# Start of the expert phase: first weight split moved to GpSimd, first token gather split by token tile and by half, with the semaphores re-counted

A Trainium2 kernel in raw Bass, reviewed for correctness before it was run.

## The reference

~~~python
import math
import jax
import jax.numpy as jnp
from jax import lax
import numpy as np
D_MODEL = 1024
BATCH = 1
SEQ = 256
DEPTH = 2
DEC_BATCH = 8
DEC_SEQ = 4
PAST_LEN = 2048
PAGE_SIZE = 128
N_MIXERS = 2
N_GLA_LAYERS = (DEPTH + 1) // 2
N_MLSTM_LAYERS = DEPTH // 2
N_DENSE_LAYERS = (DEPTH + 1) // 2
N_MOE_LAYERS = DEPTH // 2
QK_W = D_MODEL // 2
V_W = D_MODEL
GLA_HEADS = 4
GLA_DK = QK_W // GLA_HEADS
GLA_DV = V_W // GLA_HEADS
GLA_RANK = 16
GLA_TAU = 16.0
GLA_IN = 2 * QK_W + 2 * V_W + GLA_RANK
MLSTM_HEADS = 8
MLSTM_DK = QK_W // MLSTM_HEADS
MLSTM_DV = V_W // MLSTM_HEADS
GATE_CAP = 15.0
FORGET_BIAS = 3.0
MLSTM_IN = 2 * QK_W + 2 * V_W + 2 * MLSTM_HEADS
CHUNK = 64
D_FF = 2816
N_EXPERTS = 8
TOP_K = 2
D_FF_EXPERT = 3584
EPS = 1e-6
F32 = jnp.float32
kernel_name = 'gla_mlstm_hybrid_moe_decode_step'
def rms_norm(x, g):
    xf = x.astype(F32)
    y = xf * lax.rsqrt(jnp.mean(xf * xf, axis=-1, keepdims=True) + EPS)
    return (y * g.astype(F32)).astype(x.dtype)
def chunk_len(t):
    return math.gcd(t, CHUNK)
def split_chunks(a, L):
    b, t, h, d = a.shape
    return a.reshape(b, t // L, L, h, d).transpose(1, 0, 3, 2, 4)
def split_gate_chunks(a, L):
    b, t, h = a.shape
    return a.reshape(b, t // L, L, h).transpose(1, 0, 3, 2)
def merge_chunks(a):
    nc, b, h, L, d = a.shape
    return a.transpose(1, 0, 3, 2, 4).reshape(b, nc * L, h, d)
def gla_recurrence(q, k, v, log_a, S0):
    L = chunk_len(q.shape[1])
    causal = jnp.tril(jnp.ones((L, L), dtype=bool))
    def step(S, blk):
        qi, ki, vi, gi = blk
        b = jnp.cumsum(gi, axis=2)
        qg = qi * jnp.exp(b)
        kg = ki * jnp.exp(-b)
        A = jnp.where(causal, jnp.einsum('bhtd,bhsd->bhts', qg, kg), 0.0)
        o = jnp.einsum('bhtd,bhdv->bhtv', qg, S) + jnp.einsum('bhts,bhsv->bhtv', A, vi)
        b_end = b[:, :, -1:, :]
        k_end = ki * jnp.exp(b_end - b)
        S_new = jnp.exp(b_end[:, :, 0, :])[..., None] * S + jnp.einsum('bhsd,bhsv->bhdv', k_end, vi)
        return S_new, o
    S_T, o = lax.scan(step, S0, (split_chunks(q, L), split_chunks(k, L),
                                 split_chunks(v, L), split_chunks(log_a, L)))
    return merge_chunks(o), S_T
def mlstm_recurrence(q, k, v, i_pre, log_f, C0, n0, m0):
    L = chunk_len(q.shape[1])
    causal = jnp.tril(jnp.ones((L, L), dtype=bool))
    def step(carry, blk):
        C, n, m = carry
        qi, ki, vi, ii, fi = blk
        F = jnp.cumsum(fi, axis=-1)
        D = jnp.where(causal, F[..., :, None] - F[..., None, :] + ii[..., None, :], -jnp.inf)
        inter = F + m[..., None]
        m_t = jnp.maximum(inter, jnp.max(D, axis=-1))
        w_inter = jnp.exp(inter - m_t)
        S = jnp.einsum('bhtd,bhsd->bhts', qi, ki) * jnp.exp(D - m_t[..., None])
        num = w_inter[..., None] * jnp.einsum('bhtd,bhdv->bhtv', qi, C) + jnp.einsum('bhts,bhsv->bhtv', S, vi)
        den = w_inter * jnp.einsum('bhtd,bhd->bht', qi, n) + jnp.sum(S, axis=-1)
        h = num / jnp.maximum(jnp.abs(den), jnp.exp(-m_t))[..., None]
        m_new = m_t[..., -1]
        w_C = jnp.exp(F[..., -1] + m - m_new)
        k_end = ki * jnp.exp(F[..., -1:] - F + ii - m_new[..., None])[..., None]
        C_new = w_C[..., None, None] * C + jnp.einsum('bhsd,bhsv->bhdv', k_end, vi)
        n_new = w_C[..., None] * n + jnp.sum(k_end, axis=2)
        return (C_new, n_new, m_new), h
    (C_T, n_T, m_T), h = lax.scan(
        step, (C0, n0, m0),
        (split_chunks(q, L), split_chunks(k, L), split_chunks(v, L),
         split_gate_chunks(i_pre, L), split_gate_chunks(log_f, L)))
    return merge_chunks(h), C_T, n_T, m_T
def gla_mixer(x, S0, w_in, w_a2, b_a, g_norm, w_out):
    b, t, _ = x.shape
    q, k, v, r, a_lr = jnp.split(x @ w_in, [QK_W, 2 * QK_W, 2 * QK_W + V_W, 2 * QK_W + 2 * V_W], axis=-1)
    log_a = jax.nn.log_sigmoid((a_lr @ w_a2 + b_a).astype(F32)) / GLA_TAU
    q = q.astype(F32).reshape(b, t, GLA_HEADS, GLA_DK)
    k = k.astype(F32).reshape(b, t, GLA_HEADS, GLA_DK) * GLA_DK ** -0.5
    v = v.astype(F32).reshape(b, t, GLA_HEADS, GLA_DV)
    o, S_T = gla_recurrence(q, k, v, log_a.reshape(b, t, GLA_HEADS, GLA_DK), S0.astype(F32))
    o = rms_norm(o, g_norm).reshape(b, t, V_W).astype(x.dtype)
    y = (jax.nn.silu(r) * o) @ w_out
    return y, S_T.astype(S0.dtype)
def mlstm_mixer(x, C0, n0, m0, w_in, b_gate, g_norm, w_out):
    b, t, _ = x.shape
    q, k, v, o_pre, g_pre = jnp.split(x @ w_in, [QK_W, 2 * QK_W, 2 * QK_W + V_W, 2 * QK_W + 2 * V_W], axis=-1)
    g = GATE_CAP * jnp.tanh((g_pre + b_gate).astype(F32) / GATE_CAP)
    i_pre = g[..., :MLSTM_HEADS]
    log_f = jax.nn.log_sigmoid(g[..., MLSTM_HEADS:])
    q = q.astype(F32).reshape(b, t, MLSTM_HEADS, MLSTM_DK)
    k = k.astype(F32).reshape(b, t, MLSTM_HEADS, MLSTM_DK) * MLSTM_DK ** -0.5
    v = v.astype(F32).reshape(b, t, MLSTM_HEADS, MLSTM_DV)
    h, C_T, n_T, m_T = mlstm_recurrence(q, k, v, i_pre, log_f, C0.astype(F32), n0.astype(F32), m0.astype(F32))
    h = rms_norm(h, g_norm).reshape(b, t, V_W).astype(x.dtype)
    y = (jax.nn.sigmoid(o_pre) * h) @ w_out
    return y, C_T.astype(C0.dtype), n_T.astype(n0.dtype), m_T.astype(m0.dtype)
def swiglu(x, w_gu, w_down):
    g, u = jnp.split(x @ w_gu, 2, axis=-1)
    return (jax.nn.silu(g) * u) @ w_down
def moe_swiglu(x, w_router, b_router, w_gu, w_down):
    probs = jax.nn.softmax((x @ w_router + b_router).astype(F32), axis=-1)
    top_p, top_i = lax.top_k(probs, TOP_K)
    top_p = top_p / jnp.sum(top_p, axis=-1, keepdims=True)
    gates = jnp.sum(jax.nn.one_hot(top_i, N_EXPERTS, dtype=F32) * top_p[..., None], axis=-2)
    y = jnp.zeros_like(x)
    for e in range(N_EXPERTS):
        y = y + (gates[..., e:e + 1] * swiglu(x, w_gu[e], w_down[e]).astype(F32)).astype(x.dtype)
    return y
def trunk(x, gla_S, m_C, m_n, m_m, weights):
    (norm_mix, norm_ffn, norm_final,
     gla_w_in, gla_w_a2, gla_b_a, gla_g_norm, gla_w_out,
     mlstm_w_in, mlstm_b_gate, mlstm_g_norm, mlstm_w_out,
     ffn_w_gu, ffn_w_down,
     moe_w_router, moe_b_router, moe_w_gu, moe_w_down) = weights
    new_S, new_C, new_n, new_m = [], [], [], []
    for i in range(DEPTH):
        j = i // N_MIXERS
        h = rms_norm(x, norm_mix[i])
        if i % N_MIXERS == 0:
            y, S = gla_mixer(h, gla_S[j], gla_w_in[j], gla_w_a2[j], gla_b_a[j], gla_g_norm[j], gla_w_out[j])
            new_S.append(S)
        else:
            y, C, n, m = mlstm_mixer(h, m_C[j], m_n[j], m_m[j], mlstm_w_in[j], mlstm_b_gate[j],
                                     mlstm_g_norm[j], mlstm_w_out[j])
            new_C.append(C)
            new_n.append(n)
            new_m.append(m)
        x = x + y
        h = rms_norm(x, norm_ffn[i])
        jf = i // 2
        if i % 2 == 0:
            x = x + swiglu(h, ffn_w_gu[jf], ffn_w_down[jf])
        else:
            x = x + moe_swiglu(h, moe_w_router[jf], moe_b_router[jf], moe_w_gu[jf], moe_w_down[jf])
    return rms_norm(x, norm_final), jnp.stack(new_S), jnp.stack(new_C), jnp.stack(new_n), jnp.stack(new_m)
def setup_inputs(seed: int = 0) -> dict:
    key = jax.random.key(seed)
    ks = jax.random.split(key, 28)
    def nrm(k, shape, s):
        return jax.random.normal(k, shape, F32) * s
    return {
        'x_prompt': nrm(ks[0], (BATCH, SEQ, D_MODEL), 1.0),
        'x_sample': nrm(ks[1], (DEC_BATCH, DEC_SEQ, D_MODEL), 1.0),
        'state_gla_S': nrm(ks[2], (N_GLA_LAYERS, DEC_BATCH, GLA_HEADS, GLA_DK, GLA_DV), 0.1),
        'state_mlstm_C': nrm(ks[3], (N_MLSTM_LAYERS, DEC_BATCH, MLSTM_HEADS, MLSTM_DK, MLSTM_DV), 0.1),
        'state_mlstm_n': nrm(ks[4], (N_MLSTM_LAYERS, DEC_BATCH, MLSTM_HEADS, MLSTM_DK), 0.1),
        'state_mlstm_m': 2.0 + nrm(ks[5], (N_MLSTM_LAYERS, DEC_BATCH, MLSTM_HEADS), 0.5),
        'norm_mix': 1.0 + nrm(ks[6], (DEPTH, D_MODEL), 0.02),
        'norm_ffn': 1.0 + nrm(ks[7], (DEPTH, D_MODEL), 0.02),
        'norm_final': 1.0 + nrm(ks[8], (D_MODEL,), 0.02),
        'gla_w_in': nrm(ks[9], (N_GLA_LAYERS, D_MODEL, GLA_IN), D_MODEL ** -0.5),
        'gla_w_a2': nrm(ks[10], (N_GLA_LAYERS, GLA_RANK, QK_W), GLA_RANK ** -0.5),
        'gla_b_a': nrm(ks[11], (N_GLA_LAYERS, QK_W), 0.1),
        'gla_g_norm': 1.0 + nrm(ks[12], (N_GLA_LAYERS, GLA_HEADS, GLA_DV), 0.02),
        'gla_w_out': nrm(ks[13], (N_GLA_LAYERS, V_W, D_MODEL), V_W ** -0.5),
        'mlstm_w_in': nrm(ks[14], (N_MLSTM_LAYERS, D_MODEL, MLSTM_IN), D_MODEL ** -0.5),
        'mlstm_b_gate': jnp.concatenate(
            [nrm(ks[15], (N_MLSTM_LAYERS, MLSTM_HEADS), 0.1),
             FORGET_BIAS + nrm(ks[16], (N_MLSTM_LAYERS, MLSTM_HEADS), 0.1)], axis=-1),
        'mlstm_g_norm': 1.0 + nrm(ks[17], (N_MLSTM_LAYERS, MLSTM_HEADS, MLSTM_DV), 0.02),
        'mlstm_w_out': nrm(ks[18], (N_MLSTM_LAYERS, V_W, D_MODEL), V_W ** -0.5),
        'ffn_w_gu': nrm(ks[19], (N_DENSE_LAYERS, D_MODEL, 2 * D_FF), D_MODEL ** -0.5),
        'ffn_w_down': nrm(ks[20], (N_DENSE_LAYERS, D_FF, D_MODEL), D_FF ** -0.5),
        'moe_w_router': nrm(ks[21], (N_MOE_LAYERS, D_MODEL, N_EXPERTS), D_MODEL ** -0.5),
        'moe_b_router': nrm(ks[22], (N_MOE_LAYERS, N_EXPERTS), 0.01),
        'moe_w_gu': nrm(ks[23], (N_MOE_LAYERS, N_EXPERTS, D_MODEL, 2 * D_FF_EXPERT), D_MODEL ** -0.5),
        'moe_w_down': nrm(ks[24], (N_MOE_LAYERS, N_EXPERTS, D_FF_EXPERT, D_MODEL), D_FF_EXPERT ** -0.5),
    }
def reference(x_prompt, x_sample, state_gla_S, state_mlstm_C, state_mlstm_n, state_mlstm_m,
              norm_mix, norm_ffn, norm_final,
              gla_w_in, gla_w_a2, gla_b_a, gla_g_norm, gla_w_out,
              mlstm_w_in, mlstm_b_gate, mlstm_g_norm, mlstm_w_out,
              ffn_w_gu, ffn_w_down,
              moe_w_router, moe_b_router, moe_w_gu, moe_w_down):
    weights = (norm_mix, norm_ffn, norm_final,
               gla_w_in, gla_w_a2, gla_b_a, gla_g_norm, gla_w_out,
               mlstm_w_in, mlstm_b_gate, mlstm_g_norm, mlstm_w_out,
               ffn_w_gu, ffn_w_down,
               moe_w_router, moe_b_router, moe_w_gu, moe_w_down)
    b = x_prompt.shape[0]
    z_S = jnp.zeros((N_GLA_LAYERS, b, GLA_HEADS, GLA_DK, GLA_DV), state_gla_S.dtype)
    z_C = jnp.zeros((N_MLSTM_LAYERS, b, MLSTM_HEADS, MLSTM_DK, MLSTM_DV), state_mlstm_C.dtype)
    z_n = jnp.zeros((N_MLSTM_LAYERS, b, MLSTM_HEADS, MLSTM_DK), state_mlstm_n.dtype)
    z_m = jnp.zeros((N_MLSTM_LAYERS, b, MLSTM_HEADS), state_mlstm_m.dtype)
    y_prompt, S_p, C_p, n_p, m_p = trunk(x_prompt, z_S, z_C, z_n, z_m, weights)
    y_sample, S_s, C_s, n_s, m_s = trunk(x_sample, state_gla_S, state_mlstm_C, state_mlstm_n,
                                         state_mlstm_m, weights)
    return (y_prompt, y_sample, S_p, C_p, n_p, m_p, S_s, C_s, n_s, m_s)
_drawn_inputs = setup_inputs
def setup_inputs(seed=0):
    import zlib
    import numpy as np
    out = dict(_drawn_inputs(seed))
    spreads = {}
    factors = {'norm_final': 8.865, 'mlstm_g_norm': 4.102, 'moe_b_router': 3.401}
    for name, (base, spread) in spreads.items():
        noise = np.random.default_rng([zlib.crc32(name.encode()), seed]).standard_normal(out[name].shape)
        drawn = base * np.exp(spread * noise) if base else spread * noise
        out[name] = jnp.asarray(drawn.astype(out[name].dtype))
    for name, factor in factors.items():
        out[name] = (out[name] * factor).astype(out[name].dtype)
    return out
~~~

## The kernel before

This version passed the check below.

Parts that the change does not touch are left out, as marked.

~~~python
from contextlib import ExitStack
import concourse.bass as bass
from concourse import mybir
F32 = mybir.dt.float32
F32R = mybir.dt.float32r
I32 = mybir.dt.int32
U32 = mybir.dt.uint32
ALU = mybir.AluOpType
ACT = mybir.ActivationFunctionType
AX_X = mybir.AxisListType.X
P = 128
D = 1024
KT = D // P
NP_, NB, NS = 256, 8, 4
NSM = NB * NS
T = NP_ + NSM
L = 128
NC = NP_ // L
TT = 3
TS = [(0, P), (P, P), (NP_, NSM)]
QK = 512
GH, GDV = 4, 256
MH, MDV = 8, 128
RANK = 16
TAU = 16.0
CAPG = 15.0
FF = 2816
NE, FE = 8, 3584
EPS = 1e-6
TINY = 1e-37
CAP = 96
MORE = 5
ITEMS = NE + MORE + 1
SLOT = 2048
COLS = SLOT // KT
RING = 7
EARLY_RING = 4
LATE_ORDER = (6, 4, 5, 2, 3, 0, 1)
SPLIT = 3
HI_SLOTS = 3
N_QK = 2 * QK // COLS
N_QKV = N_QK + D // COLS
FFT = FF // P
FBLK = FF // COLS
DG = [(0, 8), (8, 8), (16, 6)]
N_MIX = 2 * QK // COLS + 2 * D // COLS + D // COLS
N_FFN = 2 * FBLK + (D // COLS) * len(DG)
N_STATIC = 2 * N_MIX + N_FFN
WIDE = 512
STEPS = FE // WIDE
HALF = KT // 2
PER = 6 * STEPS
WORK = 24576
STACK = 3 * NSM
BIG = 1024.0
S_TURN = (6, 7, 0, 1, 2, 5, 3, 4)
S_FIRST = 6
# ... lines 58 to 181 left out
GB, UB, YB, TB, MB = (0, 1), (2, 3), (4, 5), 6, 7
LAST = ((GB[0], 0), (GB[1], 0), (UB[0], 0), (UB[1], 0), (TB, 0), (MB, 1))
GAB = (GB[1], UB[1])
GATE_ROW = 32
LOW_ROW = 32
LOOP_TURNS = {0: 4, 1: 4, 2: 4, 3: 4, 4: 1, 5: 1, 6: STEPS, 7: 1}
ROWS = T + CAP
MANY = 4096
def trunk_kernel(nc, ins, outs):
    uses, static_turns = bank_plan()
    (y_p, y_s, S_p, C_p, n_p, m_p, S_s, C_s, n_s, m_s) = outs
    h_rows = nc.dram_tensor("h_rows", [ROWS, D], F32, kind="Internal").ap()
    x_rows = nc.dram_tensor("x_rows", [ROWS, D], F32, kind="Internal").ap()
    with ExitStack() as ctx:
        def sb(name, shape, dt=F32):
            return ctx.enter_context(nc.sbuf_tensor(name, shape, dt))
        def sem(name):
            return ctx.enter_context(nc.semaphore(name))
        with nc.sbuf_tensor("ring", [P, RING * SLOT], F32) as ring:
# ... lines 201 to 203 left out
        with nc.sbuf_tensor("hT_split", [P, KT * T], F32R) as hT_split:
# ... lines 205 to 207 left out
        psum = [ctx.enter_context(nc.psum_tensor(f"bank{b}", [P, 512], F32)) for b in range(8)]
# ... lines 209 to 271 left out
        with nc.sbuf_tensor("work", [P, WORK], F32) as work_mem:
            work = work_mem
        with nc.sbuf_tensor("work_split", [P, WORK], F32R) as work_split_mem:
# ... lines 275 to 346 left out
        def es(name, shape, dt=F32):
            return expert_mem.enter_context(nc.sbuf_tensor(name, shape, dt))
# ... lines 349 to 446 left out
        dmp_ready = sem("dmp_ready")
        dexp_ready = sem("dexp_ready")
        qw_ready = sem("qw_ready")
        norm_ready = sem("norm_ready")
        n_new_ready = sem("n_new_ready")
        prompt_S_stored = sem("prompt_S_stored")
        prompt_C_stored = sem("prompt_C_stored")
        small_stored = sem("small_stored")
        pad_zero = sem("pad_zero")
        tok_cleared = sem("tok_cleared")
        w_rt_scaled = sem("w_rt_scaled")
        g_loaded = sem("g_loaded")
        hg_ready = sem("hg_ready")
        h_scaled = sem("h_scaled")
        rsq_ready = sem("rsq_ready")
        rmean_ready = sem("rmean_ready")
        rinv_ready = sem("rinv_ready")
        r_ready = sem("r_ready")
        gates_ready = sem("gates_ready")
# ... lines 466 to 492 left out
        N_CONST = 42
        N_FIRST = 5
        N_SMALL = 16 * 8
        N_LATE = 16 * 12
        S_DONE = 16 * S_FIRST
        C_DONE = S_DONE + 32 * NB
        def slot(i):
            s = i % EARLY_RING
            return ring[:, s * SLOT:(s + 1) * SLOT], s
        def expert_slot(j):
            s = LATE_ORDER[j % RING]
            return ring[:, s * SLOT:(s + 1) * SLOT], s
        def loads_before(s):
            return len(range(s, N_STATIC, EARLY_RING)) if s < EARLY_RING else 0
        def full(name):
            b, k = uses[name]
            return bank_full[b], k + 1
# ... lines 510 to 512 left out
        def loop_full(b, k, i):
            return bank_full[b], i * LOOP_TURNS[b] + (static_turns[b] + k + 1)
        def loop_before(b, k, i):
            return bank_free[b], i * LOOP_TURNS[b] + (static_turns[b] + k)
        def mixer_loads(l, w_in, w_out):
# ... lines 518 to 540 left out
        PART_AT, PART_N, PART_BEFORE = (0, N_MIX, N_MIX + N_FFN), (N_QKV, N_FFN, N_QKV), (-1, N_QKV - 1, N_QKV + N_FFN - 1)
        QUARTER = SLOT // 4
# ... lines 543 to 547 left out
        GATE_AT = (N_QKV, N_MIX + N_FFN + N_QKV)
# ... lines 549 to 555 left out
        OUT_AT = (N_MIX - D // COLS, N_STATIC - D // COLS)
# ... lines 557 to 565 left out
        def by_half(ap, a):
            return ap.rearrange("(j a) k v -> a k j v", a=2)[a]
        def split_free(eng, j, i):
            if j == SPLIT - 1:
                eng.wait_ge(bank_full[YB[1]], i + static_turns[YB[1]])
                return
            if j < SPLIT:
# ... lines 573 to 586 left out
        HI_TURNS = STEPS + 2
# ... lines 588 to 667 left out
        def _(gp):
# ... lines 669 to 720 left out
            def normed_low(l):
                gp.wait_ge(*full(("L0lr", "L1g")[l]))
                for kt in range(KT):
                    gp.wait_ge(thi_ready, KT * l + kt + 1)
                    gp.tensor_tensor(th_lo[kt], hT[:, kt, :], th_hi[kt].bitcast(F32), ALU.subtract).then_inc(tlo_ready, 1)
                raw, hi, lo = gate_parts(l, 0)
                gp.wait_ge(gatehi_ready, 4 * l + 1)
                gp.tensor_tensor(lo, raw, hi.bitcast(F32), ALU.subtract).then_inc(gatelo_first, 1)
                gp.wait_ge(gatelo_first, l + 1)
            normed_low(0)
            gp.wait_ge(*full("L0vt7"))
            gp.memset(v3_all[STACK:P, :].bitcast(F32), 0.0).then_inc(p_zero, 1)
            gp.wait_ge(p_zero, 1)
            gp.memset(P0[L // 2:P, :, :, 0:L // 2], 0.0).then_inc(p_zero, 1)
            for b in range(6):
                load_S(b)
            gp.wait_ge(*full("L0o1b"))
            load_S(6)
            gp.wait_ge(p_zero, 2)
# ... lines 740 to 780 left out
            def load_C(b):
                for a in range(2):
                    gp.dma_start(Cs[b][64 * a:64 * a + 64], by_half(ins["state_mlstm_C"][0, b], a))\
                        .then_inc(S_loaded[b], 16)
            gp.wait_ge(*full("Fw7"))
            gp.memset(area(0, MH * T), 0.0).then_inc(qz_zero, 1)
            gp.memset(area(2304, MH * T), 0.0).then_inc(qz_zero, 1)
# ... lines 788 to 790 left out
            normed_low(1)
            gp.wait_ge(*full("L1vt7"))
            gp.memset(v3_all[STACK:P, :].bitcast(F32), 0.0).then_inc(p_zero, 1)
            gp.wait_ge(p_zero, 4)
            for b in range(NB):
                load_C(b)
            gp.wait_ge(*full(f"L1up{NC - 1}b"))
            gp.memset(kb1.bitcast(F32), 0.0).then_inc(p_zero, 1)
            gp.wait_ge(*copied(f"L1up{NC - 1}a"))
# ... lines 800 to 823 left out
            gp.memset(x_acc[:, 2, :], 0.0).then_inc(tok_cleared, 1)
            gp.memset(h_tok[:, 2, :], 0.0).then_inc(tok_cleared, 1)
            gp.iota(gate_token[:, :, 1:2], [[P, TT], [0, 1]], -MANY, 1, **small).then_inc(tok_ready, 1)
            gp.iota(pad_row[:, :], [[0, 1]], T, 1, **small).then_inc(tok_ready, 1)
            gp.memset(turn_mark[:, :], 0.0).then_inc(marked, 1)
            gp.iota(row_now[:, :], [[0, 1]], T, 1).then_inc(tok_ready, 1)
            gp.wait_ge(tok_ready, 3)
            gp.wait_ge(scattered, 16)
            def token_rows(dram, sbuf, done, back=False):
                for tt, (t0, n) in enumerate(TS):
                    a, b = dram[t0:t0 + n, :], sbuf[0:n, tt, :]
                    gp.dma_start(*((b, a) if back else (a, b))).then_inc(done, 16)
            for kt in range(KT):
                gp.wait_ge(*copied(f"Mx{kt}"))
            token_rows(x_rows, x_acc, rows_stored)
            gp.wait_ge(h_scaled, TT)
            token_rows(h_rows, h_tok, rows_stored)
            table_steps = [0]
            def table_step(ins_):
                table_steps[0] += 1
                ins_.then_inc(g_chain, 1)
                gp.wait_ge(g_chain, table_steps[0])
# ... lines 846 to 870 left out
            with gp.Fori(0, n_items) as i:
                gp.wait_ge(*loop_before(MB, 0, i))
                for b in YB:
                    gp.wait_ge(bank_free[b], i + (static_turns[b] + 1))
                gp.wait_ge(marked, i * 2 + 1)
                gp.tensor_tensor(turn_mark[:, :], pad_row[0:1, :], pad_row[0:1, :], ALU.add).then_inc(marked, 1)
                gp.indirect_dma_start(x_rows[:, :], bass.IndirectOffsetOnAxis(ap=row_now[:, :], axis=0), ye, None,
                                      compute_op=ALU.add).then_inc(scattered, 16)
                gp.wait_ge(*loop_before(MB, 1, i))
                gp.wait_ge(marked, i * 2 + 2)
                gp.tensor_tensor(turn_mark[:, :], pad_row[0:1, :], pad_row[0:1, :], ALU.add).then_inc(marked, 1)
# ... lines 882 to 888 left out
        def _(pe):
# ... lines 890 to 895 left out
            def end(mm, name):
                mm.then_inc(bank_full[uses[name][0]], 1)
            pe.wait_ge(const_ready, N_FIRST)
            bk = begin("x0")
# ... lines 900 to 916 left out
            def norm(i, name):
# ... lines 918 to 922 left out
                normed[0] = i // 2
            def rows_of(bk, w, src, c, n, m):
                for kt in range(n):
                    if normed[0] is not None:
# ... lines 927 to 929 left out
                return mm
            def three(out, w_hi_, w_lo_, x_hi, x_lo, first, last):
                pe.matmul(out, w_hi_, x_hi, start=first, stop=False, skip_group_check=True)
                pe.matmul(out, w_hi_, x_lo, start=False, stop=False, skip_group_check=True)
# ... lines 934 to 1414 left out
            pe.matmul(bk[:, 0:TT * NE], before[:, :], chosen[:, :, :], start=True, stop=False, skip_group_check=True)
            for s in range(TT):
                n = TT - s
                mm = pe.matmul(bk[:, (s + 1) * NE:(TT + 1) * NE].rearrange("p (a e) -> p a e", a=n), ones[:, :],
                               chosen[:, s, :].unsqueeze(1).broadcast_to([P, n, NE]), start=False, stop=(s == TT - 1),
                               skip_group_check=True)
            end(mm, "Mrank")
            for n in range(2):
                pe.matmul(psum[uses["Mga1"][0]][:, 0:T], ones[:, :], going[:, :], start=True, stop=True)
            def gather(bank_of):
                for half in range(2):
                    b = bank_of(half)
                    for m in range(4):
                        kt = 4 * half + m
                        for tt in range(TT):
                            mm = pe.matmul(psum[b][:, m * CAP:(m + 1) * CAP], h_tok[:, tt, kt * P:(kt + 1) * P], sel[:, tt, :],
                                           start=(tt == 0), stop=(tt == TT - 1))
                    mm.then_inc(bank_full[b], 1)
            def first_bank(half):
                begin(f"Mga{half}")
                return uses[f"Mga{half}"][0]
            pe.wait_ge(h_scaled, TT)
            pe.wait_ge(sel_ready, 1)
            gather(first_bank)
            def item_rows(out):
                for tt in range(TT):
                    mm = pe.matmul(out[0:CAP, 0:2], sel[:, tt, :], gate_token[:, tt, :], start=(tt == 0), stop=(tt == TT - 1))
                return mm
            pe.wait_ge(gates_ready, 1)
            end(item_rows(begin("Mgt")), "Mgt")
            pe.wait_ge(items_ready, 1)
            n_items = pe.value_load(tab_i[0:1, 15:16], min_val=NE, max_val=NE + MORE)
            def scatter(n, i):
                half, tt = divmod(n, TT)
                b, k = LAST[n]
                pe.wait_ge(ye_lo_ready, half + 1)
                pe.wait_ge(*loop_before(b, k, i))
                cols = slice(half * 512, (half + 1) * 512)
                pe.matmul(psum[b][:, :], selT[:, tt * P:(tt + 1) * P], ye_hi[:, cols], start=True, stop=False, skip_group_check=True)
                pe.matmul(psum[b][:, :], selT[:, tt * P:(tt + 1) * P], ye_lo[:, cols], start=False, stop=True,
                          skip_group_check=True).then_inc(bank_full[b], 1)
            def output_read(i):
                for b in YB:
                    pe.wait_ge(bank_free[b], i + (static_turns[b] + 1))
            pe.wait_ge(pad_zero, 2)
            with pe.Fori(0, n_items) as i:
                def parts(kind, nth, x):
                    at = expert_at[kind, nth, x]
                    pe.wait_ge(wlo_ready, i * PER + (at + 1))
                    k = 2 if kind == "d" else HALF
                    return [w[:, at % SPLIT, :].rearrange("p (k n) -> p k n", k=k) for w in (w_hi, w_lo)]
                def project(kind, nth):
                    b = (GB if kind == "g" else UB)[nth % 2]
                    pe.wait_ge(*loop_before(b, nth // 2, i))
                    for x in range(2):
                        hi, lo = parts(kind, nth, x)
                        for m in range(HALF):
                            kt = x * HALF + m
                            mm = three(psum[b][0:CAP, :], xg_hi[:, kt, :], xg_lo[:, kt, :], hi[:, m, :], lo[:, m, :],
                                       kt == 0, kt == KT - 1)
                        mm.then_inc(*((split_used, 1) if x == 0 else (bank_full[b], 1)))
                def turn_act(nth):
                    pe.wait_ge(*loop_before(UB[nth % 2], nth // 2 + 1, i))
                    pe.wait_ge(*loop_before(TB, nth, i))
                    for f in range(4):
                        mm = pe.transpose(psum[TB][:, f * CAP:(f + 1) * CAP], act[:, f * P:(f + 1) * P], ident[0:CAP, 0:CAP])
                    mm.then_inc(bank_full[TB], 1)
                def down(nth, xs=(0, 1)):
                    pe.wait_ge(*loop_before(TB, nth + 1, i))
                    if nth == 0:
                        output_read(i)
                    for x in xs:
                        hi, lo = parts("d", nth, x)
                        for half in range(2):
# ... lines 1489 to 1494 left out
                            if end_:
                                mm.then_inc(bank_full[YB[half]], 1)
                        if not end_:
                            mm.then_inc(split_used, 1)
                def next_tokens(i):
                    pe.wait_ge(gathered, i * 16 + 16)
                    for half in range(2):
                        b = GAB[half]
                        pe.wait_ge(*loop_before(b, 3, i))
                        for m in range(4):
                            kt = 4 * half + m
                            mm = pe.transpose(psum[b][:, m * CAP:(m + 1) * CAP], xg_tok[:, kt * P:(kt + 1) * P], ident[0:CAP, 0:CAP])
                        mm.then_inc(bank_full[b], 1)
                for b in GAB:
                    pe.wait_ge(*loop_before(b, 0, i))
                project("g", 0)
                project("u", 0)
                for nth in range(1, STEPS):
                    project("g", nth)
                    turn_act(nth - 1)
                    if nth == 3:
                        pe.wait_ge(sel_ready, i + 2)
                        pe.wait_ge(*loop_before(MB, 0, i))
                        item_rows(psum[MB]).then_inc(bank_full[MB], 1)
                    project("u", nth)
                    if nth < STEPS - 1:
                        down(nth - 1)
                next_tokens(i)
                down(STEPS - 2, (0,))
                turn_act(STEPS - 1)
                down(STEPS - 2, (1,))
                down(STEPS - 1)
            pe.wait_ge(last_ready, 1)
            pe.wait_ge(*loop_before(MB, 0, n_items))
            for tt in range(TT):
                mm = pe.transpose(psum[MB][0:CAP, tt * P:(tt + 1) * P], sel[:, tt, :], ident[:, :])
            mm.then_inc(bank_full[MB], 1)
            pe.wait_ge(*loop_before(MB, 1, n_items))
            for n in range(6):
                scatter(n, n_items)
        @block.scalar
        def _(ac):
# ... lines 1537 to 1541 left out
            def take(name):
                b, k = uses[name]
                ac.wait_ge(bank_full[b], k + 1)
                return psum[b]
            def free(ins_, name):
                ins_.then_inc(bank_free[uses[name][0]], 1)
            one, zero = one_col[:, 0:1], one_col[:, 1:2]
            for tt in range(2):
# ... lines 1550 to 1553 left out
            def norm(i, name, source, readers, dst, late=1, between=(), inside={}):
                if readers:
                    ac.wait_ge(*full(readers))
                g0 = [0, 16, 8, 24][i]
                squared = 0
# ... lines 1559 to 1578 left out
            def first_bits(g, n):
                raw, hi, _ = split_parts(g, n)
                i = PART_AT[g] + n
                ac.wait_ge(slot_loaded[i % EARLY_RING], 16 * (i // EARLY_RING + 1))
                if n >= HI_SLOTS:
                    ac.wait_ge(*static_loads[i - HI_SLOTS][1])
                elif g == 1:
                    ac.wait_ge(*full(f"L0w{(1, 3, 7)[n]}"))
                ac.activation(hi, raw, ACT.Copy).then_inc(fhi_ready, 1)
            def gate_bits(l, n):
                raw, hi, _ = gate_parts(l, n)
                i = GATE_AT[l] + n
                ac.wait_ge(slot_loaded[i % EARLY_RING], 16 * (i // EARLY_RING + 1))
                if n >= 2:
                    ac.wait_ge(*full(f"L{l}r{2 * n - 3}"))
                ac.activation(hi, raw, ACT.Copy).then_inc(gatehi_ready, 1)
            def normed_hi(l, kts):
# ... lines 1596 to 1598 left out
            def out_bits(l, n):
                raw, hi, _ = out_parts(l, n)
                i = OUT_AT[l] + n
                ac.wait_ge(slot_loaded[i % EARLY_RING], 16 * (i // EARLY_RING + 1))
                if l == 0 and n == 0:
                    ac.wait_ge(own_done, 1)
# ... lines 1605 to 1609 left out
                if l == 1 and n == 0:
                    ac.wait_ge(*full("L1den"))
                if l == 1 and n == 3:
                    ac.wait_ge(S_stored, C_DONE)
# ... lines 1614 to 1820 left out
            for kt in range(KT):
# ... lines 1822 to 1827 left out
                if kt in (KT - 3, KT - 1):
# ... lines 1829 to 1831 left out
                    for tt, (t0, n) in enumerate(TS):
                        ac.activation(squares[0:n, tt, cols], x_acc[0:n, tt, cols], ACT.Square, bias=zero[0:n],
                                      accum_out=st[0:n, part, tt:tt + 1]).then_inc(rsq_ready, 1)
            ac.wait_ge(rmean_ready, 1)
            ac.activation(r_tok[:, :], st[:, 2, :], ACT.Abs_reciprocal_sqrt, bias=zero).then_inc(rinv_ready, 1)
            ac.wait_ge(r_ready, 1)
            ac.wait_ge(hg_ready, KT)
            for tt, (t0, n) in enumerate(TS):
                ac.activation(h_tok[0:n, tt, :], h_tok[0:n, tt, :], ACT.Copy, scale=r_tok[0:n, tt:tt + 1]).then_inc(h_scaled, 1)
            ac.wait_ge(logit_ready, 1)
            ac.activation(st[:, 0, :], st[:, 5, :], ACT.Exp, bias=zero).then_inc(prob_ready, 1)
            def weight_hi(j, i, first=False):
                src, s = expert_slot(j)
                ac.wait_ge(slot_loaded[s], i * (16 * PER // RING) + 16 * (loads_before(s) + j // RING + 1))
                if not first:
                    split_free(ac, j, i)
                ac.activation(w_hi[:, j % SPLIT, :], src, ACT.Copy).then_inc(whi_ready, 1)
            ac.wait_ge(*full("L1w7"))
            weight_hi(0, 0, first=True)
            ac.wait_ge(items_ready, 1)
            n_items = ac.value_load(tab_i[0:1, 15:16], min_val=NE, max_val=NE + MORE)
            def read_output(i, out):
                ac.wait_ge(scattered, i * 16 + 16)
                for half in range(2):
                    b = YB[half]
                    ac.wait_ge(bank_full[b], i + static_turns[b])
                    ac.wait_ge(*loop_before(b, 0, i))
                    yield b, ac.activation(out[:, half * 512:(half + 1) * 512], psum[b][0:CAP, :], ACT.Copy, scale=slot_gate[:, 0:1])
            def next_hi(i):
                for half in range(2):
                    ac.wait_ge(*loop_full(GAB[half], 3, i))
                    ac.activation(xg_hi[:, 4 * half:4 * half + 4, :],
                                  psum[GAB[half]][:, 0:4 * CAP].rearrange("p (k c) -> p k c", k=4), ACT.Copy).then_inc(hi_ready, 1)
            ac.wait_ge(pad_zero, 2)
            with ac.Fori(0, n_items) as i:
                for j in range(1, PER):
# ... lines 1868 to 1875 left out
                    if due and due[0] == "g" and due[2] == 1:
                        t = due[1]
                        b = GB[t % 2]
                        ac.wait_ge(*loop_full(b, t // 2, i))
                        ac.wait_ge(*loop_before(UB[t % 2], t // 2, i))
                        ac.activation(sg[:, t % 2, :], psum[b][0:CAP, :], ACT.Silu, bias=zero[0:CAP]).then_inc(bank_free[b], 1)
                        if t:
# ... lines 1883 to 1887 left out
            for i, (b, k) in enumerate(LAST):
                half, tt = divmod(i, TT)
                n, cols = TS[tt][1], slice(half * 512, (half + 1) * 512)
                ac.wait_ge(*loop_before(b, k + 1, n_items))
                ac.activation(h_tok[0:n, tt, cols], x_acc[0:n, tt, cols], ACT.Square, bias=zero[0:n], scale=D ** -0.5,
                              accum_out=st[0:n, half, tt:tt + 1]).then_inc(fsq_ready, 1)
# ... lines 1894 to 1906 left out
        def _(ve):
# ... lines 1908 to 1912 left out
            def take(name):
                b, k = uses[name]
                ve.wait_ge(bank_full[b], k + 1)
                return psum[b]
            def free(ins_, name):
                ins_.then_inc(bank_free[uses[name][0]], 1)
            def free_step(ins_, name):
                free(ins_, name)
# ... lines 1921 to 1927 left out
            def row_lo(parts, x, done):
                ve.tensor_tensor(parts[LOW_ROW:LOW_ROW + MH, :], x, parts[0:MH, :].bitcast(F32), ALU.subtract).then_inc(done, 1)
            def gain(i, kt):
                g0 = [0, 16, 8, 24][i]
                return par[:, g0 + kt:g0 + kt + 1]
            def input_lo(i, hi, lo, kt):
                ve.wait_ge(hhi_ready, KT * i + kt + 1)
                stt(lo[:, kt, :], xT[:, kt, :], gain(i, kt), hi[:, kt, :].bitcast(F32), ALU.mult, ALU.subtract).then_inc(hlo_ready, 1)
            def norm(i, name):
                free(ve.tensor_scalar(rbc[:, 0, :], take(name)[:, 0:T], 1.0 / D, EPS, ALU.mult, ALU.add), name)
# ... lines 1938 to 1940 left out
                polish(rbc[:, 0, :], rbc[:, 1, :], rbc[:, 0, :],
                       lambda ins_: ins_.then_inc(rbc_ready, 1))
                ve.wait_ge(rbc_ready, i + 1)
            def normed(i):
                for kt in range(KT):
                    stt(hT[:, kt, :], xT[:, kt, :], gain(i, kt), rbc[:, 1, :], ALU.mult, ALU.mult).then_inc(h_ready, 1)
            def mixer_lo(g, n):
                raw, hi, lo = split_parts(g, n)
                ve.wait_ge(fhi_ready, PART_BEFORE[g] + n + 1)
                ve.tensor_tensor(lo, raw, hi.bitcast(F32), ALU.subtract).then_inc(mlo_ready, 1)
            def residual(prefix, tiles_):
                for m in tiles_:
# ... lines 1953 to 2331 left out
            def sample_queries():
# ... lines 2333 to 2337 left out
                ve.tensor_tensor(n_new[:, :, :], n_new[:, :, :], n_inc[:, :, NC:NC + NB], ALU.add).then_inc(n_new_ready, 1)
                ve.wait_ge(*full("L1sc2"))
                step(ve.memset(qm1_mem, 0.0))
                out = qm1_mem.rearrange("p (b x) -> p b x", b=NB)[:, :, 0:MH * NSM].rearrange("p b (g t) -> p b g t", g=MH)[:, :, :, 0:NS]
# ... lines 2342 to 2349 left out
            for c in range(NC):
                new, old = C1[:, (c + 1) % 2], C1[:, c % 2]
                ve.wait_ge(*full(f"L1up{c}a"))
                if c == 0:
                    step(ve.memset(new, 0.0))
# ... lines 2355 to 2401 left out
            row_lo(row_parts, rows[:, 0, :], f_ready)
            ve.tensor_copy(m_chunk[:, 2, 0:1], rows[:, 2, 0:1]).then_inc(bank_free[uses["L1ns"][0]], 1)
            keep_memory(7)
            gated("L1", num, MH, 1, 44, clear_rows)
            def token_gain(kt):
                ve.wait_ge(*copied(f"Mx{kt}"))
                cols = slice(kt * P, (kt + 1) * P)
                ve.tensor_tensor(h_tok[:, 0:2, cols], x_acc[:, 0:2, cols], g_ffn[:, cols].unsqueeze(1).broadcast_to([P, 2, P]), ALU.mult)
                ve.tensor_tensor(h_tok[0:NSM, 2, cols], x_acc[0:NSM, 2, cols], g_ffn[0:NSM, cols], ALU.mult).then_inc(hg_ready, 1)
            residual("L1w", (0, 1))
            out_lo(1, 3)
            ve.wait_ge(tok_cleared, 2)
            ve.wait_ge(g_loaded, 16)
            for m in range(2, KT):
                residual("L1w", (m,))
                for kt in token_after[m]:
                    token_gain(kt)
            ve.wait_ge(rsq_ready, 2 * TT)
            step(ve.tensor_tensor(st[:, 2, :], st[:, 0, :], st[:, 1, :], ALU.add))
            ve.tensor_scalar(st[:, 2, :], st[:, 2, :], 1.0 / D, EPS, ALU.mult, ALU.add).then_inc(rmean_ready, 1)
            ve.wait_ge(rmean_ready, 1)
            ve.wait_ge(rinv_ready, 1)
            polish(st[:, 2, :], r_tok[:, :], st[:, 4, :], lambda ins_: ins_.then_inc(r_ready, 1))
            ve.wait_ge(r_ready, 1)
            bk = take("Mlog")
# ... lines 2427 to 2434 left out
            step(ins_)
            ve.tensor_tensor(st[:, 5, :], top_p[:, :, 1], top_p[:, :, 0], ALU.subtract).then_inc(logit_ready, 1)
            for tt in range(TT):
                ins_ = ve.max_index(top_i[:, tt, :], top_p[:, tt, :], lg[:, tt, :])
            step(ins_)
            step(ve.tensor_copy(top_f[:, :, :], top_i[:, :, :]))
            e_no = expert_no[:, :].unsqueeze(1).broadcast_to([P, TT, NE])
            step(ve.tensor_tensor(oh1[:, :, :], e_no, spread(top_f[:, :, 0:1]), ALU.is_equal))
            step(ve.tensor_tensor(oh2[:, :, :], e_no, spread(top_f[:, :, 1:2]), ALU.is_equal))
            ve.tensor_tensor(chosen[:, 0:2, :], oh1[:, 0:2, :], oh2[:, 0:2, :], ALU.add)
            ve.tensor_tensor(chosen[0:NSM, 2, :], oh1[0:NSM, 2, :], oh2[0:NSM, 2, :], ALU.add).then_inc(chosen_ready, 1)
            bk = take("Mrank")
            pos3 = tab_pos[:, :].rearrange("p (i t) -> p t i", t=TT)
            stt(pos3[:, :, 0:NE], bk[:, 0:TT * NE].rearrange("p (t e) -> p t e", t=TT), BIG, chosen[:, :, :], ALU.add, ALU.mult)
            free_step(ve.tensor_copy(count[:, :], bk[:, TT * NE:(TT + 1) * NE]), "Mrank")
            def select(at, ready):
                for tt in range(TT):
                    ins_ = ve.tensor_scalar(sel[:, tt, :], slot_no[:, :], tab_pos[:, at(tt)], None, ALU.is_equal)
                ins_.then_inc(ready, 1)
            select(lambda tt: slice(tt, tt + 1), sel_ready)
            step(ve.tensor_tensor(flag[:, :, :], count[:, :].unsqueeze(1).broadcast_to([P, 2, NE]), cand_skip[:, :, :], ALU.is_gt))
            f16 = flag[:, :, :].rearrange("p k e -> p (k e)")
            o16 = order[:, :, :].rearrange("p k e -> p (k e)")
            step(ve.tensor_tensor_scan(o16, ones[:, 0:2 * NE], f16, 0.0, ALU.mult, ALU.add))
            step(ve.tensor_scalar(tab_f[:, 15:16], o16[:, 2 * NE - 1:2 * NE], float(NE), None, ALU.add))
            ve.tensor_copy(tab_i[:, 15:16], tab_f[:, 15:16]).then_inc(items_ready, 1)
            ve.wait_ge(prob_ready, 1)
            step(ve.tensor_scalar(st[:, 1, :], st[:, 0, :], 1.0, None, ALU.add))
            step(ve.reciprocal(st[:, 1, :], st[:, 1, :]))
# ... lines 2464 to 2470 left out
            ve.tensor_copy(gate_token[:, :, 0:1], gates[:, :, 0:1]).then_inc(gates_ready, 1)
            def weight_lo(j, i):
                src, s = expert_slot(j)
                ve.wait_ge(whi_ready, i * PER + (j + 1))
                ve.tensor_tensor(w_lo[:, j % SPLIT, :], src, w_hi[:, j % SPLIT, :].bitcast(F32), ALU.subtract)\
                    .then_inc(wlo_ready, 1)
            step(ve.tensor_tensor(o16, o16, f16, ALU.mult))
            ve.tensor_tensor(pick[:, :, :], o16.unsqueeze(1).broadcast_to([P, MORE, 2 * NE]),
                             more_no[:, :].unsqueeze(2).broadcast_to([P, MORE, 2 * NE]), ALU.is_equal).then_inc(pick_ready, 1)
            weight_lo(0, 0)
            def tokens_lo(half, bk):
                o = slice(4 * half, 4 * half + 4)
                return ve.tensor_tensor(xg_lo[:, o, :], bk[:, 0:4 * CAP].rearrange("p (k c) -> p k c", k=4),
                                        xg_hi[:, o, :].bitcast(F32), ALU.subtract)
            for half in range(2):
                bk = take(f"Mga{half}")
                ve.tensor_copy(xg_hi[:, 4 * half:4 * half + 4, :], bk[:, 0:4 * CAP].rearrange("p (k c) -> p k c", k=4)).then_inc(hi_ready, 1)
                ve.wait_ge(hi_ready, half + 1)
                free(tokens_lo(half, bk), f"Mga{half}")
            def next_rows(bk):
                ve.tensor_copy(gate_next[:, :], bk[0:CAP, 0:1])
                return ve.tensor_scalar(row_next[:, :], bk[0:CAP, 1:2], float(MANY), pad_row[:, 0:1], ALU.add, ALU.min)
            free(next_rows(take("Mgt")), "Mgt")
            ve.wait_ge(items_ready, 1)
            n_items = ve.value_load(tab_i[0:1, 15:16], min_val=NE, max_val=NE + MORE)
            def add_piece(n, i):
                half, tt = divmod(n, TT)
                b, k = LAST[n]
                m = TS[tt][1]
                ve.wait_ge(*loop_full(b, k, i))
                o = x_acc[0:m, tt, half * 512:(half + 1) * 512]
                ve.tensor_tensor(o, o, psum[b][0:m, :], ALU.add).then_inc(bank_free[b], 1)
            def output_lo(half):
# ... lines 2504 to 2508 left out
            def turned_lo(nth, i):
                ve.wait_ge(hi_ready, i * HI_TURNS + (2 + nth + 1 + (2 if nth == STEPS - 1 else 0)))
                ve.tensor_tensor(aT_lo[nth % 2], psum[TB][:, 0:4 * CAP].rearrange("p (f c) -> p f c", f=4),
                                 aT_hi[nth % 2].bitcast(F32), ALU.subtract).then_inc(bank_free[TB], 1)
            with ve.Fori(0, n_items) as i:
                for j in range(1, PER):
                    due = expert_order[j - SPLIT] if j >= SPLIT else None
                    if due and due[0] == "u" and due[2] == 1:
                        t = due[1]
                        b = UB[t % 2]
                        ve.wait_ge(*loop_before(GB[t % 2], t // 2 + 1, i))
                        ve.wait_ge(*loop_full(b, t // 2, i))
                        ve.tensor_tensor(act[:, :], sg[:, t % 2, :], psum[b][0:CAP, :], ALU.mult).then_inc(bank_free[b], 1)
                    weight_lo(j, i)
                    if due and due[0] == "g" and due[2] == 1 and due[1]:
                        turned_lo(due[1] - 1, i)
                    if due == ("g", 1, 0):
                        ve.wait_ge(table_ready, 1)
                        ve.tensor_copy(gate_token[:, :, 0:1], tab_gate[:, bass.ds(i * TT + TT, TT)].unsqueeze(2))
                        select(lambda tt: bass.ds(i * TT + (TT + tt), 1), sel_ready)
                    if due == ("g", 4, 0):
                        ve.wait_ge(*loop_full(MB, 0, i))
                        ve.wait_ge(scattered, i * 16 + 32)
                        ve.tensor_copy(slot_gate[:, :], gate_next[:, :])
                        ve.tensor_copy(row_now[:, :], row_next[:, :]).then_inc(row_taken, 1)
                        ve.wait_ge(row_taken, i + 1)
                        next_rows(psum[MB]).then_inc(bank_free[MB], 1)
                    if due == ("u", STEPS - 1, 1):
                        turned_lo(STEPS - 1, i)
                        for half in range(2):
                            ve.wait_ge(hi_ready, i * HI_TURNS + (2 + STEPS - 1 + half + 1))
                            tokens_lo(half, psum[GAB[half]]).then_inc(bank_free[GAB[half]], 1)
                weight_lo(0, i + 1)
            for tt in range(TT):
# ... lines 2543 to 2556 left out
            ve.wait_ge(finv_ready, 1)
            polish(st[:, 4, :], st[:, 5, :], st[:, 3, :], lambda ins_: ins_.then_inc(fr_ready, 1))
            ve.wait_ge(fr_ready, 1)
            for tt in range(1, TT):
# ... lines 2561 to 2564 left out
_INS = ["x_prompt", "x_sample", "state_gla_S", "state_mlstm_C", "state_mlstm_n", "state_mlstm_m",
# ... lines 2566 to 2568 left out
_OUTS = [(1, NP_, D), (NB, NS, D), (1, 1, GH, P, GDV), (1, 1, MH, 64, MDV), (1, 1, MH, 64), (1, 1, MH),
         (1, NB, GH, P, GDV), (1, NB, MH, 64, MDV), (1, NB, MH, 64), (1, NB, MH)]
def kernel(**inputs):
# ... lines 2572 to 2577 left out
    for name in _INS:
        a = _np.ascontiguousarray(inputs[name])
        arrays[f"in_{name}_dram"] = a
        ins[name] = nc.dram_tensor(f"in_{name}_dram", a.shape, _mybir.dt.from_np(a.dtype), kind="ExternalInput").ap()
    for i, shape in enumerate(_OUTS):
        outs.append(nc.dram_tensor(f"out_{i}_dram", shape, _mybir.dt.float32, kind="ExternalOutput").ap())
# ... lines 2584 to 2587 left out
~~~

## The change

The change shortens the path from the router to the first expert matmul. GpSimd, idle at that point, splits the first expert weight slot into its high and low parts, so ScalarE and VectorE are free for the router work. The first gather runs token tile by token tile as `h_tok` and `sel` become ready. Its second half moves behind the `Mgt` matmul, and the first `project("g", 0)` waits for each half of the gathered tokens only when it needs that half.

~~~diff
--- before.py
+++ after.py
@@ -452,8 +452,9 @@
         prompt_S_stored = sem("prompt_S_stored")
         prompt_C_stored = sem("prompt_C_stored")
         small_stored = sem("small_stored")
         pad_zero = sem("pad_zero")
+        sel_first = sem("sel_first")
         tok_cleared = sem("tok_cleared")
         w_rt_scaled = sem("w_rt_scaled")
         g_loaded = sem("g_loaded")
         hg_ready = sem("hg_ready")
@@ -832,8 +833,15 @@
             def token_rows(dram, sbuf, done, back=False):
                 for tt, (t0, n) in enumerate(TS):
                     a, b = dram[t0:t0 + n, :], sbuf[0:n, tt, :]
                     gp.dma_start(*((b, a) if back else (a, b))).then_inc(done, 16)
+            src, s = expert_slot(0)
+            gp.wait_ge(*full("L1w7"))
+            gp.wait_ge(slot_loaded[s], 16 * (loads_before(s) + 1))
+            gp.tensor_copy(w_hi[:, 0, :], src).then_inc(whi_ready, 1)
+            gp.wait_ge(whi_ready, 1)
+            gp.wait_ge(rsq_ready, 2 * TT)
+            gp.tensor_tensor(w_lo[:, 0, :], src, w_hi[:, 0, :].bitcast(F32), ALU.subtract).then_inc(wlo_ready, 1)
             for kt in range(KT):
                 gp.wait_ge(*copied(f"Mx{kt}"))
             token_rows(x_rows, x_acc, rows_stored)
             gp.wait_ge(h_scaled, TT)
@@ -1420,29 +1428,27 @@
                                skip_group_check=True)
             end(mm, "Mrank")
             for n in range(2):
                 pe.matmul(psum[uses["Mga1"][0]][:, 0:T], ones[:, :], going[:, :], start=True, stop=True)
-            def gather(bank_of):
-                for half in range(2):
-                    b = bank_of(half)
+            def gather(half):
+                bk = begin(f"Mga{half}")
+                for tt in range(TT):
+                    if half == 0:
+                        pe.wait_ge(h_scaled, tt + 1)
+                        pe.wait_ge(sel_first, tt + 1)
                     for m in range(4):
                         kt = 4 * half + m
-                        for tt in range(TT):
-                            mm = pe.matmul(psum[b][:, m * CAP:(m + 1) * CAP], h_tok[:, tt, kt * P:(kt + 1) * P], sel[:, tt, :],
-                                           start=(tt == 0), stop=(tt == TT - 1))
-                    mm.then_inc(bank_full[b], 1)
-            def first_bank(half):
-                begin(f"Mga{half}")
-                return uses[f"Mga{half}"][0]
-            pe.wait_ge(h_scaled, TT)
-            pe.wait_ge(sel_ready, 1)
-            gather(first_bank)
+                        mm = pe.matmul(bk[:, m * CAP:(m + 1) * CAP], h_tok[:, tt, kt * P:(kt + 1) * P], sel[:, tt, :],
+                                       start=(tt == 0 and m == 0), stop=(tt == TT - 1), skip_group_check=True)
+                end(mm, f"Mga{half}")
+            gather(0)
             def item_rows(out):
                 for tt in range(TT):
                     mm = pe.matmul(out[0:CAP, 0:2], sel[:, tt, :], gate_token[:, tt, :], start=(tt == 0), stop=(tt == TT - 1))
                 return mm
             pe.wait_ge(gates_ready, 1)
             end(item_rows(begin("Mgt")), "Mgt")
+            gather(1)
             pe.wait_ge(items_ready, 1)
             n_items = pe.value_load(tab_i[0:1, 15:16], min_val=NE, max_val=NE + MORE)
             def scatter(n, i):
                 half, tt = divmod(n, TT)
@@ -1466,8 +1472,10 @@
                 def project(kind, nth):
                     b = (GB if kind == "g" else UB)[nth % 2]
                     pe.wait_ge(*loop_before(b, nth // 2, i))
                     for x in range(2):
+                        if kind == "g" and nth == 0:
+                            pe.wait_ge(*loop_before(GAB[x], 0, i))
                         hi, lo = parts(kind, nth, x)
                         for m in range(HALF):
                             kt = x * HALF + m
                             mm = three(psum[b][0:CAP, :], xg_hi[:, kt, :], xg_lo[:, kt, :], hi[:, m, :], lo[:, m, :],
@@ -1504,17 +1512,15 @@
                         for m in range(4):
                             kt = 4 * half + m
                             mm = pe.transpose(psum[b][:, m * CAP:(m + 1) * CAP], xg_tok[:, kt * P:(kt + 1) * P], ident[0:CAP, 0:CAP])
                         mm.then_inc(bank_full[b], 1)
-                for b in GAB:
-                    pe.wait_ge(*loop_before(b, 0, i))
                 project("g", 0)
                 project("u", 0)
                 for nth in range(1, STEPS):
                     project("g", nth)
                     turn_act(nth - 1)
                     if nth == 3:
-                        pe.wait_ge(sel_ready, i + 2)
+                        pe.wait_ge(sel_ready, i + 1)
                         pe.wait_ge(*loop_before(MB, 0, i))
                         item_rows(psum[MB]).then_inc(bank_full[MB], 1)
                     project("u", nth)
                     if nth < STEPS - 1:
@@ -1839,16 +1845,15 @@
             for tt, (t0, n) in enumerate(TS):
                 ac.activation(h_tok[0:n, tt, :], h_tok[0:n, tt, :], ACT.Copy, scale=r_tok[0:n, tt:tt + 1]).then_inc(h_scaled, 1)
             ac.wait_ge(logit_ready, 1)
             ac.activation(st[:, 0, :], st[:, 5, :], ACT.Exp, bias=zero).then_inc(prob_ready, 1)
-            def weight_hi(j, i, first=False):
+            def weight_hi(j, i):
                 src, s = expert_slot(j)
                 ac.wait_ge(slot_loaded[s], i * (16 * PER // RING) + 16 * (loads_before(s) + j // RING + 1))
-                if not first:
-                    split_free(ac, j, i)
+                split_free(ac, j, i)
                 ac.activation(w_hi[:, j % SPLIT, :], src, ACT.Copy).then_inc(whi_ready, 1)
             ac.wait_ge(*full("L1w7"))
-            weight_hi(0, 0, first=True)
+            ac.wait_ge(whi_ready, 1)
             ac.wait_ge(items_ready, 1)
             n_items = ac.value_load(tab_i[0:1, 15:16], min_val=NE, max_val=NE + MORE)
             def read_output(i, out):
                 ac.wait_ge(scattered, i * 16 + 16)
@@ -2446,13 +2451,13 @@
             bk = take("Mrank")
             pos3 = tab_pos[:, :].rearrange("p (i t) -> p t i", t=TT)
             stt(pos3[:, :, 0:NE], bk[:, 0:TT * NE].rearrange("p (t e) -> p t e", t=TT), BIG, chosen[:, :, :], ALU.add, ALU.mult)
             free_step(ve.tensor_copy(count[:, :], bk[:, TT * NE:(TT + 1) * NE]), "Mrank")
-            def select(at, ready):
+            def select(at):
                 for tt in range(TT):
-                    ins_ = ve.tensor_scalar(sel[:, tt, :], slot_no[:, :], tab_pos[:, at(tt)], None, ALU.is_equal)
-                ins_.then_inc(ready, 1)
-            select(lambda tt: slice(tt, tt + 1), sel_ready)
+                    yield ve.tensor_scalar(sel[:, tt, :], slot_no[:, :], tab_pos[:, at(tt)], None, ALU.is_equal)
+            for ins_ in select(lambda tt: slice(tt, tt + 1)):
+                ins_.then_inc(sel_first, 1)
             step(ve.tensor_tensor(flag[:, :, :], count[:, :].unsqueeze(1).broadcast_to([P, 2, NE]), cand_skip[:, :, :], ALU.is_gt))
             f16 = flag[:, :, :].rearrange("p k e -> p (k e)")
             o16 = order[:, :, :].rearrange("p k e -> p (k e)")
             step(ve.tensor_tensor_scan(o16, ones[:, 0:2 * NE], f16, 0.0, ALU.mult, ALU.add))
@@ -2476,22 +2481,24 @@
                     .then_inc(wlo_ready, 1)
             step(ve.tensor_tensor(o16, o16, f16, ALU.mult))
             ve.tensor_tensor(pick[:, :, :], o16.unsqueeze(1).broadcast_to([P, MORE, 2 * NE]),
                              more_no[:, :].unsqueeze(2).broadcast_to([P, MORE, 2 * NE]), ALU.is_equal).then_inc(pick_ready, 1)
-            weight_lo(0, 0)
             def tokens_lo(half, bk):
                 o = slice(4 * half, 4 * half + 4)
                 return ve.tensor_tensor(xg_lo[:, o, :], bk[:, 0:4 * CAP].rearrange("p (k c) -> p k c", k=4),
                                         xg_hi[:, o, :].bitcast(F32), ALU.subtract)
-            for half in range(2):
+            def first_tokens(half):
                 bk = take(f"Mga{half}")
                 ve.tensor_copy(xg_hi[:, 4 * half:4 * half + 4, :], bk[:, 0:4 * CAP].rearrange("p (k c) -> p k c", k=4)).then_inc(hi_ready, 1)
                 ve.wait_ge(hi_ready, half + 1)
                 free(tokens_lo(half, bk), f"Mga{half}")
             def next_rows(bk):
                 ve.tensor_copy(gate_next[:, :], bk[0:CAP, 0:1])
                 return ve.tensor_scalar(row_next[:, :], bk[0:CAP, 1:2], float(MANY), pad_row[:, 0:1], ALU.add, ALU.min)
+            first_tokens(0)
             free(next_rows(take("Mgt")), "Mgt")
+            first_tokens(1)
+            ve.wait_ge(wlo_ready, 1)
             ve.wait_ge(items_ready, 1)
             n_items = ve.value_load(tab_i[0:1, 15:16], min_val=NE, max_val=NE + MORE)
             def add_piece(n, i):
                 half, tt = divmod(n, TT)
@@ -2524,9 +2531,10 @@
                         turned_lo(due[1] - 1, i)
                     if due == ("g", 1, 0):
                         ve.wait_ge(table_ready, 1)
                         ve.tensor_copy(gate_token[:, :, 0:1], tab_gate[:, bass.ds(i * TT + TT, TT)].unsqueeze(2))
-                        select(lambda tt: bass.ds(i * TT + (TT + tt), 1), sel_ready)
+                        *_, ins_ = select(lambda tt: bass.ds(i * TT + (TT + tt), 1))
+                        ins_.then_inc(sel_ready, 1)
                     if due == ("g", 4, 0):
                         ve.wait_ge(*loop_full(MB, 0, i))
                         ve.wait_ge(scattered, i * 16 + 32)
                         ve.tensor_copy(slot_gate[:, :], gate_next[:, :])
~~~

## The check

The check is the build for the chip, then a run in the instruction-level simulator with its race detector on. The run must end, and the outputs must be finite and agree with the reference within bounds. The ways it can end:

A. it passes
B. a data race: two accesses to the same memory (SBUF, PSUM or DRAM) that nothing orders, a PSUM bank conflict among them
C. a semaphore race: a wait that different increments can meet, or an increment or clear that is not ordered with a wait and can change what the wait sees
D. deadlock or hang: instructions wait on each other for ever, whether the build finds the cycle, the simulator stops, or the run times out
E. NaN or inf turns up in an output or on the way
F. wrong values: finite, but they differ from the reference by more than the check allows
G. a read of memory that was never written or still holds another tile's data, or an access out of bounds
H. the build refuses the kernel: no space, an operand or instruction that the hardware rules do not allow, or a check of the builder such as low-precision accumulation
I. the chip stops the program with an error

## The review, before the run

**First weight split on GpSimd (most risk).** `gp.tensor_copy(w_hi[:, 0, :], src)` now runs once `full("L1w7")` and the slot load are in. Before, ScalarE wrote this block after `logit_ready`, so it inherited much more ordering. `w_hi` and `w_lo` come from `expert_mem`, which appears to share space with the mixer's work area.
- Operands of the L1 output matmuls are finished at `L1w7`. The old ScalarE code named the same wait.
- The state stores are behind it too. `ac.wait_ge(S_stored, C_DONE)` sits in `out_bits(1, 3)`, which feeds those matmuls.
- `w_lo[:, 0, :]` has the extra wait `gp.wait_ge(rsq_ready, 2 * TT)`. Two column parts times three tiles give six increments, so every `squares` write has completed.
- The overlay map is not shown. Any other late user of `w_hi[:, 0]` would be a race. This place deserves the least trust.

The read of `w_hi` follows `gp.wait_ge(whi_ready, 1)`. That wait is needed, because the Trainium skill's GPSIMD Engine Reference gives no completion guarantee between consecutive Pool instructions. Writing F32R from GpSimd has precedent in `th_lo`.

**`whi_ready` and `wlo_ready`.**
- GpSimd makes each of them 1.
- ScalarE waits `whi_ready >= 1` before its first increment, and VectorE waits `wlo_ready >= 1` before its own. Each count therefore has only one possible source.
- VectorE's `i * PER + (j + 1)` asks for 2 at j=1, which is GpSimd plus one ScalarE increment. PE's first wait is 1. Totals per trip stay at 42.
- The old VectorE wait on `whi_ready` also carried ScalarE's history. `ve.wait_ge(prob_ready, 1)` still carries everything up to `Exp`.

**Slot 6.** `expert_slot(0)` gives slot 6 and `loads_before(6)` is 0, so the wait is 16, as before. `wlo_ready` 1 now means both GpSimd reads of the slot are complete.

**Deadlock.** GpSimd waits on `L1w7` and `rsq_ready`. It already had to wait for all `Mx` copies and for `h_scaled`; `h_scaled` lies further along the same chain. ScalarE's new wait needs only the GpSimd copy. No visible cycle appears.

**Gather accumulation.** Only `tt == 0 and m == 0` has start. The Trainium skill's PSUM page says this clears the written-bits of the whole bank over the written quadrants, here all four since M is 128. Columns for m=1..3 at tt=0 therefore overwrite, and tt=1,2 accumulate. Width is 4·96 = 384 of 512. `Mrank` already relies on the same rule. The summation order over tt is unchanged.

**Gather inputs.** `h_scaled` and `sel_first` each get three ordered increments, and PE waits tt+1 on each. The cleared rows of tile 2 reach PE through `tok_cleared`, `hg_ready` and `h_scaled`.

**Order of `Mga0`, `Mgt`, `Mga1`.** PE and VectorE use the same new order. `gates_ready` is incremented before `first_tokens(0)`. A cycle would need `Mgt` to follow `Mga1` in one bank. The loop's use of `GAB` and `MB` points to banks 1, 3 and 7.

**Per-half wait in the loop.** `loop_before(GAB[x], 0, i)` asks for `4*i + static_turns`. The last turn of each bank is freed by `tokens_lo(half, ...)`, so x=0 covers kt 0..3 and x=1 covers kt 4..7. At trip 0 this needs `Mga{half}` in `GAB[half]`. The plan is hidden, but the removed loop over `GAB` relied on those banks.

**`sel_ready`.** The first selection no longer increments it, so each trip adds one and PE waits `i + 1`. A rewrite of `sel` follows VectorE's takes of `Mgt` and `Mga1`, or the `MB` wait of the previous trip.

**Generator `select`.** The for loop emits each instruction and then attaches its increment. `*_, ins_ =` drains all three and marks the last. No visible caller keeps the old signature.

**`hi_ready`.** VectorE still gives 1 and 2. ScalarE's first loop increment needs `turn_act(0)`, which is after `project("g", 0)` has seen both halves.

Chances: A 72%, B 13%, C 3%, D 3%, E 1%, F 3%, G 2%, H 2%, I 1%.

Forecast: A.

## The result

The version passed the check. It also gave the right result on a Trainium2 chip.

## Which parts matter

Each of these was run through the same check:

- the change without its part at lines 1424 to 1445 (from `def gather(bank_of):`) of the kernel before: deadlocked ("DeadlockException: Deadlock detected! / simulate(): machine quiescent with 12 timeline(s) still parked — deadlock: /   core 0 I-1446: parked on SemWait { wait: SyncWait { sync_type: semaphore, id: 142, ant_name: Some("bank_free7"), wait_mode: sem_ge_reg, wait_value: None, wait_reg: Some("Pool_tmp_1442") }, receive_overhead_ns: 8 }")
- the change without its part at lines 1516 to 1850 (from `pe.wait_ge(sel_ready, i + 2)`) of the kernel before: failed with a data race ("RaceCondition: Single-core race (core 0) / WRITE(w_hi) without proper synchronization with prior op READ(w_hi) which is Pool instruction #172, but this WRITE is only synchronized with Pool instructions through #166. / Prior Instruction I-1389 :  PL TensorTensor wait:S[rsq_ready]>=6 out=[dt.float32r@w_lo_set:[[6144, 128], [1, 2048]]] in=[dt.float32@ring_set+12288:[[14336, 128], [1, 2048]], dt.float32@w_hi_set:[[6144, 128], [1, 2048]]] op=AluOpType.subtract  update:S[wlo_ready]++1")

## Why

The riskiest move is that GpSimd now writes block 0 of `w_hi` and `w_lo`, and the other engines must accept that write as the first one.

**One writer for the first split.** GpSimd's copy raises `whi_ready` to 1, and its subtract, behind `gp.wait_ge(whi_ready, 1)`, raises `wlo_ready` to 1. ScalarE no longer writes block 0 before the loop; it executes `ac.wait_ge(whi_ready, 1)` in place of that write. VectorE executes `ve.wait_ge(wlo_ready, 1)` before its loop. So each early count has one source, and VectorE's wait for j=1, value 2, now means GpSimd plus one ScalarE copy.

The run without the part at 1516 to 1850 restores `weight_hi(0, 0, first=True)` and failed with a race: a write of `w_hi` not ordered after GpSimd's subtract, which reads `w_hi`. The restored write fits that report. It skips `split_free` and waits for nothing that GpSimd raises with its subtract or later. That run also restored other lines, so it does not isolate the write fully.

The tool text confirms two figures: the subtract waits `rsq_ready` at 6, which is `2 * TT`, and reads `ring` at 12288, which is slot 6 of 2048 elements.

**The split of `sel_ready`.** The first selection now raises `sel_first` once per tile, and `sel_ready` starts at 0 when the loop begins. Both PE waits had to follow.
- The gather: the old line was `pe.wait_ge(sel_ready, 1)`, ahead of the gather. In the new VectorE code the only increment of `sel_ready` is in the loop, behind `first_tokens(0)`, which takes `Mga0`. PE fills `Mga0` only after that wait. With the part at 1424 to 1445 left out, PE and VectorE wait on each other. That run deadlocked. The wait it prints, on `bank_free7` with a Pool register, belongs to GpSimd in its loop. It is a waiter further down, since bank 7 is `MB`.
- The loop: `i + 1` matches one increment per trip. With `i + 2`, PE on trip 0 would wait for 2 before filling `MB`. VectorE, having raised `sel_ready` to 1 at `("g", 1, 0)`, would raise it again only in the next trip, behind its wait for `MB` at `("g", 4, 0)` of trip 0. This is not run on its own; the second run restored the line too but stopped first on the race.

**The gather's sums.** With `tt` outermost, four column groups are open in one bank. `start=(tt == 0 and m == 0)` clears the written-bits of the bank once. Groups m=1..3 then overwrite at tt=0, and everything adds at tt=1 and 2. Had `start=(tt == 0)` stayed, each later m would clear the bits of the earlier ones, and m=0..2 would lose tile 0 when tt=1 arrives. Not run.

**Gather inputs and the new order.** PE waits `tt + 1` on `h_scaled` and on `sel_first`, each raised three times in tile order. PE emits `Mga0`, `Mgt`, `Mga1`, and VectorE takes them in that order.

**Halves at loop entry.** `project("g", 0)` waits `loop_before(GAB[x], 0, i)` before half x. The bank is freed by `tokens_lo` of that half, which follows the write of `xg_hi`. A wait for `GAB[0]` alone does not cover kt 4..7. The `wlo_ready` wait in `parts` for half 1 may order them too, since VectorE's in-loop `weight_lo` comes after `first_tokens(1)`; no run separates the two waits.

**Not settled.** No run removes only the `rsq_ready` wait, only the `whi_ready` wait inside GpSimd, or only the `L1w7` wait. The overlay of `w_hi` and `w_lo` on earlier memory is not printed, so the passing race check is the evidence that those waits suffice.

## On a chip

The Trainium skill's GPSIMD Engine Reference says that program order does not order a GpSimd instruction after the part of the previous one that a different core wrote. The copy and the subtract cover the same partitions, so each core reads what it wrote itself and that rule does not reach this pair; the code puts a semaphore wait between them all the same. Here a run on a Trainium2 chip also gave the right result, but how far it tests each single wait is not shown.

## The review in hindsight

The forecast of A was right. The deciding step was the count of sources: "Each count therefore has only one possible source." It covers both `whi_ready` and `wlo_ready`, and the run that brought ScalarE's first write back raced on exactly that block.

The `sel_ready` step also held: "The first selection no longer increments it, so each trip adds one and PE waits `i + 1`." The deadlocked run shows what a leftover wait on the old count does. The review's readings of slot 6 and of six `rsq_ready` increments match the operands and the wait in the race report.

The doubt put on the overlay of `w_hi` was fair and was closed only by the run. The reason given for the `whi_ready` wait inside GpSimd was too wide, since the skill's rule concerns partitions that a different core wrote.

## What to carry to other kernels

When a producer's first signal moves to a new semaphore, recount every wait on the old one, before the loop and inside it: one leftover wait deadlocked here, and the printed waiter was an engine further down. When the first write of a rotating buffer moves to another engine, remove the old writer in the same change and make it wait for the new one, or the two can race. When the loop order of a matmul group is turned so that several column groups are open in one PSUM bank, check which matmuls carry start: each one clears the written-bits of the whole bank in the quadrants it writes, so a group still open there overwrites its partial sum at its next matmul.
